# A change to a kernel

A Trainium2 kernel in Tile for eight cores. Each change is traced through the code before it is run; then its result is given, and at the end why.

## The inputs

From the reference program:

~~~python
D_MODEL = 1024
BATCH = 1
SEQ = 128
DEPTH = 1
DEC_BATCH = 1
DEC_SEQ = 2048
PAST_LEN = 128
GRID_W = 64
EPS = 1e-6
A_WIDTH = D_MODEL // 2
A_HEADS = 4
A_DV = A_WIDTH // A_HEADS
A_KWIDTH = A_WIDTH // 2
A_DK = A_KWIDTH // A_HEADS
A_RANK = 16
A_TAU = 16.0
A_CHUNK = 64
B_WIDTH = D_MODEL // 4
B_KSIZE = 31
C_WIDTH = D_MODEL // 4
C_HEADS = 4
C_HEAD_DIM = C_WIDTH // C_HEADS
C_CHUNK = 128
MIX_WIDTH = A_WIDTH + B_WIDTH + C_WIDTH
D_FF = 4 * D_MODEL
N_MOD = 6
IN_SPLITS = (
    A_KWIDTH,
    2 * A_KWIDTH,
    2 * A_KWIDTH + A_WIDTH,
    2 * A_KWIDTH + 2 * A_WIDTH,
    2 * A_KWIDTH + 2 * A_WIDTH + 2 * A_RANK,
    2 * A_KWIDTH + 2 * A_WIDTH + 2 * A_RANK + 2 * B_WIDTH,
)
IN_WIDTH = 2 * A_KWIDTH + 2 * A_WIDTH + 2 * A_RANK + 2 * B_WIDTH + 2 * C_WIDTH
kernel_name = "hybrid_gla_conformer_gmlp_diffusion_step"
_drawn_inputs = setup_float32
def setup_float32(seed: int = 0) -> dict:
    key = jax.random.key(0)
    ks = jax.random.split(key, 32)
    f32 = jnp.float32
    L = DEPTH
    def nrm(k, shape, scale):
        return jax.random.normal(k, shape, f32) * scale
    return {
        "x_prompt": nrm(ks[0], (BATCH, SEQ, D_MODEL), 1.0),
        "x_sample": nrm(ks[1], (DEC_BATCH, DEC_SEQ, D_MODEL), 1.0),
        "c": nrm(ks[2], (DEC_BATCH, D_MODEL), 1.0),
        "state_gla": nrm(ks[3], (DEC_BATCH, DEPTH, 2, A_HEADS, A_DK, A_DV), 1.0),
        "c_ctx": nrm(ks[4], (D_MODEL,), 1.0),
        "w_mod": nrm(ks[5], (L, D_MODEL, N_MOD * D_MODEL), 0.5 * D_MODEL ** -0.5),
        "b_mod": nrm(ks[6], (L, N_MOD * D_MODEL), 0.05),
        "norm1_g": 1.0 + nrm(ks[7], (L, D_MODEL), 0.05),
        "w_in": nrm(ks[8], (L, D_MODEL, IN_WIDTH), D_MODEL ** -0.5),
        "w_a_gate": nrm(ks[9], (L, 2, A_RANK, A_KWIDTH), A_RANK ** -0.5),
        "b_a_gate": nrm(ks[10], (L, 2, A_KWIDTH), 0.5),
        "a_norm_g": 1.0 + nrm(ks[11], (L, A_DV), 0.05),
        "w_dw": nrm(ks[12], (L, B_KSIZE, 1, B_WIDTH), B_KSIZE ** -0.5),
        "b_ln_g": 1.0 + nrm(ks[13], (L, B_WIDTH), 0.05),
        "b_ln_b": nrm(ks[14], (L, B_WIDTH), 0.05),
        "c_ln_g": 1.0 + nrm(ks[15], (L, C_WIDTH), 0.05),
        "c_ln_b": nrm(ks[16], (L, C_WIDTH), 0.05),
        "w_s": nrm(ks[17], (L, C_HEADS, C_CHUNK, C_CHUNK), C_CHUNK ** -0.5),
        "b_s": 1.0 + nrm(ks[18], (L, C_HEADS, C_CHUNK), 0.1),
        "w_out": nrm(ks[19], (L, MIX_WIDTH, D_MODEL), MIX_WIDTH ** -0.5),
        "norm2_g": 1.0 + nrm(ks[20], (L, D_MODEL), 0.05),
        "w_ff1": nrm(ks[21], (L, D_MODEL, D_FF), D_MODEL ** -0.5),
        "w_ff2": nrm(ks[22], (L, D_FF, D_MODEL), D_FF ** -0.5),
        "final_g": 1.0 + nrm(ks[23], (D_MODEL,), 0.05),
    }
def setup_float32(seed=0):
    import zlib
    import numpy as np
    out = dict(_drawn_inputs(seed))
    spreads = {}
    factors = {'state_gla': 8.0,
     'a_norm_g': 6.779,
     'b_ln_g': 8.0,
     'b_ln_b': 8.0,
     'c_ln_g': 8.0,
     'c_ln_b': 8.0,
     'b_s': 5.139,
     'norm2_g': 4.658}
    for name, (base, spread) in spreads.items():
        noise = np.random.default_rng([zlib.crc32(name.encode()), seed]).standard_normal(out[name].shape)
        drawn = base * np.exp(spread * noise) if base else spread * noise
        out[name] = __import__('jax').numpy.asarray(drawn.astype(out[name].dtype))
    for name, factor in factors.items():
        out[name] = (out[name] * factor).astype(out[name].dtype)
    return out
def setup_inputs():
    return {k: jnp.asarray(v).astype(jnp.bfloat16) for k, v in setup_float32(0).items()}
~~~

## The kernel

This version passes the check below. Parts that the changes do not touch are left out, as marked.

~~~python
import concourse.bass as bass
from concourse import mybir
from concourse.replica_groups import get_cc_xor_peer_info
BF = mybir.dt.bfloat16
F32 = mybir.dt.float32
AF = mybir.ActivationFunctionType
ALU = mybir.AluOpType
EPS = 1e-6
NARM = 512
ALL = [list(range(8))]
def input_shard_spec():
    eight = ("core_a", "core_b", "hbm")
    return {
        "x_sample": (None, eight, None),
        "c": (None, eight),
        "c_ctx": (eight,),
        "w_mod": (None, eight, None),
    }
def kernel(tc, ins, outs):
    nc = tc.nc
    PE, ACT, DVE, POOL, SP = nc.tensor, nc.scalar, nc.vector, nc.gpsimd, nc.sync
    y_prompt, y_sample, new_state = outs
    W_IN, W_OUT, W_F1 = 0, 41984, 41984 + 16384
    NOSYNC = mybir.DependencyInfo(mybir.DependencyClass.NoSync, mybir.DependencyReason.SCHED_ONLY)
    SYNC = mybir.DependencyInfo(mybir.DependencyClass.Sync, mybir.DependencyReason.DATA)
    def after(later, earlier, why):
        tc.add_manual_dep(later.ins, earlier.ins.name, SYNC, reason=why)
    with (
        tc.tile_pool(name="wp", bufs=1) as wp,
        tc.tile_pool(name="keep", bufs=1) as kp,
        tc.psum_pool(name="ps", bufs=8) as pp,
    ):
        def ps(shape, dtype=F32, name="ps"):
            return pp.tile(shape, dtype, name=name, tag="ps")
        def kt(shape, dtype, name):
            return kp.tile(shape, dtype, name=name, tag=name)
        mixer = tc.tile_pool(name="mixer", bufs=1)
        mp = mixer.__enter__()
        def mt(shape, dtype, name, bufs=None, tag=None):
            tag = tag or name
            return mp.tile(shape, dtype, name=name, tag=tag) if bufs is None else mp.tile(
                shape, dtype, name=name, tag=tag, bufs=bufs)
        def rstd(out, in_):
            ACT.activation(out=out, in_=in_, func=AF.Ln, bias=epsc[0:out.shape[0], :])
            ACT.activation(out=out, in_=out, func=AF.Exp, scale=-0.5)
# ... lines 46 to 52 left out
        def load(out, in_):
            d = SP.dma_start(out=out, in_=in_)
            if len(stream) >= depth[0]:
                after(d, stream[-depth[0]], "few weight loads in flight")
            elif gate and len(stream):
                after(d, gate[0], "weights behind the first exchange")
            stream.append(d)
        ENG = mybir.EngineType
# ... lines 61 to 66 left out
        wlr = wp.tile([128, 8, 128], BF, name="wlr", offset=W_F1 + 2 * 16384 + 4096)
# ... lines 68 to 74 left out
        wm2 = wp.tile([128, 4096], BF, name="wm2", offset=W_F1 + 16384)
# ... lines 76 to 88 left out
        def vload(eng, key):
            src = ins[key]
            full = src[:] if len(src.shape) == 1 else src[:].flatten()
            o = voff[key]
            dst = vst[0][o:o + vn_[key], :] if o < 58 else vst[1][o - 58:o - 58 + vn_[key], :]
            eng.dma_start(out=dst, in_=full.rearrange("(r p) -> r p", p=128))
# ... lines 95 to 110 left out
        def vec(key, i=0, n=1):
            return vT[:, voff[key] + i:voff[key] + i + n]
        warm = ps([128, 128])
        def keep_warm(n):
            for _ in range(n):
                PE.matmul(warm[:], zt[:], zt[:], start=True, stop=True)
# ... lines 117 to 123 left out
        DVE.tensor_single_scalar(out=chalf[:], in_=cps[:], scalar=0.5, op=ALU.mult)
        scT = mt([128, 2], BF, "scT")
        DVE.scalar_tensor_tensor(out=scT[:], in0=cth[:], scalar=1.0, in1=chalf[:], op0=ALU.add, op1=ALU.mult)
        keep_warm(5)
        def modmm(wm, nch, warm_at=None):
            mps = ps([128, nch, 2])
            for i in range(nch):
                if i == warm_at:
                    keep_warm(6)
                PE.matmul(mps[:, i, :], wm[:, i * 128:(i + 1) * 128], scT[:], start=True, stop=True)
            return mps
        def modx(mps, nch, mine, every):
            gate.append(DVE.tensor_copy(out=mine[:, 0:2 * nch], in_=mps[:].rearrange("p i w -> p (i w)")))
            with tc.collective(replica_groups=ALL, shared_outs=[every[:]], sems=1) as cc:
                (recv,) = cc.sems
                inc = cc.remote_dma_broadcast_einops(every[:], mine[:], remote_sem=recv, repeat="R p f -> S p R f")
                trig.append(cc.last_trigger)
                cc.wait_inc(recv, inc, acquire=[every[:]])
            return every
        def modT(every, nch, base, name):
            total = ps([128, nch, 2])
            for r in range(8):
                PE.matmul(total[:].rearrange("p i w -> p (i w)"), ident[:], every[:, r, 0:2 * nch], start=(r == 0),
                          stop=(r == 7))
            t = kt([128, 2, nch], F32, "mod" + name)
            DVE.tensor_tensor(out=t[:], in0=total[:].rearrange("p i w -> p w i"), op=ALU.add,
                              in1=vec("b_mod", base, nch).unsqueeze(1).to_broadcast([128, 2, nch]))
            return t
# ... lines 152 to 154 left out
        def queue(p):
            if trig:
                tc.add_manual_dep(p.ins, trig[-1].ins.name, NOSYNC, reason="in this order")
            trig.append(p)
        def squares(i):
            for h, sl in enumerate((slice(0, 512), slice(512, 1024))):
                n = xs[i].shape[0]
                junk = mt([n, 512], BF, "junk", bufs=2, tag="lx")
                if h:
                    DVE.tensor_tensor_reduce(out=junk[:], in0=xs[i][:, sl], in1=xs[i][:, sl], scale=1.0 / 1024,
                                             scalar=EPS, op0=ALU.mult, op1=ALU.add, accum_out=ss[0:n, i, 1:2])
                else:
                    ACT.activation(out=junk[:], in_=xs[i][:, sl], func=AF.Square, scale=1.0 / 32,
                                   accum_out=ss[0:n, i, 0:1])
        def rms(i):
            n = xs[i].shape[0]
            queue(POOL.tensor_tensor(out=ss[0:n, i, 0:1], in0=ss[0:n, i, 0:1], in1=ss[0:n, i, 1:2], op=ALU.add))
            queue(POOL.tensor_tensor(out=rs[0:n, i:i + 1], in0=ss[0:n, i, 0:1], in1=mhalf[0:n, :], op=ALU.pow))
        def diag(i, eng=DVE):
            n = xs[i].shape[0]
            d = mt([n, n], BF, f"dg{i}")
            eng.tensor_scalar(out=d[:], in0=ident[0:n, 0:n], scalar1=rs[0:n, i:i + 1], scalar2=None, op0=ALU.mult)
            dg.append(d)
        squares(0)
# ... lines 179 to 193 left out
        def normed(i):
            for k in range(8):
                PE.matmul(xhp[i][k // 4][:, k % 4, :], xs[i][:, k * 128:(k + 1) * 128], dg[i][:], start=(k % 4 == 0),
                          stop=True, skip_group_check=True)
        def staged(i, m, copy):
            copy(out=xh[:, 4 * m:4 * m + 4, i * 128:i * 128 + 128], in_=xhp[i][m][:])
# ... lines 200 to 206 left out
        DVE.tensor_copy(out=vT[:, 0:58], in_=vps0[:, 0:58])
# ... lines 208 to 219 left out
        DVE.scalar_tensor_tensor(out=A1[:], in0=m1[:, :, 8:16], scalar=1.0, op0=ALU.add, op1=ALU.mult,
                                 in1=vec("norm1_g", 0, 8).unsqueeze(1).to_broadcast([128, 2, 8]))
        DVE.tensor_copy(out=xT[:, :, 0:16], in_=vps0[:, 64:192].rearrange("p (k c) -> p k c", c=16))
# ... lines 223 to 227 left out
        for g, (a, b) in groups.items():
# ... lines 229 to 233 left out
            for h in range(8 // kk):
                t = wp.tile([128, kk, b - a], BF, name=f"wi_{g}{h}", offset=o)
                o += kk * (b - a) * 2
                wi[g].append(t)
        def load_win(g):
            a, b = groups[g]
            for h, t in enumerate(wi[g]):
                kk = t.shape[1]
                load(t[:], win[:, h * kk:(h + 1) * kk, a:b])
        def W(g, k, a, b):
            kk = wi[g][0].shape[1]
            return wi[g][k // kk][:, k % kk, a:b]
# ... lines 246 to 269 left out
        s0 = mt([128, 4, 128], BF, "s0")
        sg = ins["state_gla"][0, 0].rearrange("z (hp g) d v -> z hp g d v", g=2)
        wo = []
        f1 = []
        f1s = ins["w_ff1"][0].rearrange("(k p) n -> p k n", p=128)
        def load_f1(j):
            base = W_F1 + j * 16384 if j < 3 else W_IN
            for q in range(4):
                t = wp.tile([128, 8, 256], BF, name=f"f1_{j}{q}", offset=base + q * 4096)
                c0 = j * 1024 + q * 256
                load(t[:], f1s[:, :, c0:c0 + 256])
                f1.append(t)
        def load_wo(q):
            t = wp.tile([128, 2, 1024], BF, name=f"wo{q}", offset=W_OUT + q * 4096)
            load(t[:], ins["w_out"][0].rearrange("(k p) n -> p k n", p=128)[:, 2 * q:2 * q + 2, :])
            wo.append(t)
        def load_rest():
            for z in range(2):
                for hp in range(2):
                    SP.dma_start(out=s0[:, z * 2 + hp, :], in_=sg[z, hp].rearrange("g d v -> (g d) v"))
            for q in range(1, 4):
                load_wo(q)
            load_f1(0)
# ... lines 293 to 315 left out
        one = mt([128, 128], BF, "one")
# ... lines 317 to 340 left out
        def prompt(a, b, x, out, op):
            x = op(out=xpt[:, :, a:b], in0=x, in1=A1[:, 1, :].unsqueeze(2).to_broadcast([128, 8, b - a]), op=ALU.mult)
            y = op(out=out, in0=xpt[:, :, a:b], in1=m1[:, 1, 0:8].unsqueeze(2).to_broadcast([128, 8, b - a]), op=ALU.add)
            return x, y
        prompt(0, 16, xhq[:, :, 0:16], hT[:, :, 0:16], DVE.tensor_tensor)
        half32 = mt([128, 2], F32, "half32")
        DVE.tensor_copy(out=half32[:], in_=half[:])
# ... lines 348 to 352 left out
        DVE.tensor_copy(out=hm[:, 0:1], in_=cmpt[:, 1, bass.ds(7 + pid, 1)])
        DVE.tensor_copy(out=hm[:, 1:2], in_=cmpt[:, 0, bass.ds(pid, 1)])
        for p in prompt(16, 46, xhs[:], xpt[:, :, 16:46], POOL.tensor_tensor):
            queue(p)
        for h in range(2):
            POOL.tensor_scalar(out=hT[:, :, 272 + 15 * h:287 + 15 * h], in0=xpt[:, :, 16 + 15 * h:31 + 15 * h],
                               scalar1=hm[:, h:h + 1], scalar2=None, op0=ALU.mult)
        mod32 = mt([128, 32], BF, "mod32")
        DVE.tensor_tensor(out=mod32[:], in0=ident[:, 0:32], in1=ident[:, 32:64], op=ALU.add)
        for g in range(2, 4):
            DVE.tensor_tensor(out=mod32[:], in0=mod32[:], in1=ident[:, 32 * g:32 * g + 32], op=ALU.add)
        def zT(grp, c0, n=128, b=272):
            p = ps([n, b])
            for k in range(8):
                PE.matmul(p[:], W(grp, k, c0, c0 + n), hT[:, k, 0:b], start=(k == 0), stop=(k == 7))
            return p
        def zown(grp, c0, n):
            p = ps([128, n, 16])
            for i in range(n):
                for k in range(8):
                    PE.matmul(p[:, i, :], W(grp, k, c0 + i * 128, c0 + i * 128 + 128), hT[:, k, 0:16], start=(k == 0),
                              stop=(k == 7))
            return p
        def zN(grp, c, a, b):
            p = ps([128, b - a])
            for k in range(8):
                PE.matmul(p[:], hT[:, k, 16 + c * 128:16 + (c + 1) * 128], W(grp, k, a, b), start=(k == 0),
                          stop=(k == 7))
            return p
# ... lines 382 to 384 left out
        def add(p, g, ks, a, b):
            for k in ks:
                PE.matmul(p[:, a:b], W(g, k, 0, 128), hT[:, k, a:b], start=(k == 0), stop=(k == 7))
# ... lines 388 to 400 left out
        DVE.tensor_copy(out=xT[:, 0:4, 16:272], in_=raws[0][:])
        DVE.tensor_copy(out=kT[:, 0, :], in_=pk0[:])
        lps, la = [], []
        def logits(c):
            lp = ps([128, 512])
            PE.matmul(lp[:], lrT[:, c * 128:(c + 1) * 128], wg[:], start=True, stop=True)
            lps.append(lp)
        logits(0)
        logits(1)
        def log_gate(c):
            lx = mt([128, 512], F32, "lx", bufs=2)
            ACT.activation(out=lx[:], in_=lps[c][:], func=AF.Abs)
            ACT.activation(out=lx[:], in_=lx[:], func=AF.Exp, scale=-1.0)
            ACT.activation(out=lx[:], in_=lx[:], func=AF.Ln, bias=1.0)
            return lx
        def log_gate2(c, lx):
            t = mt([128, 512], BF, f"la{c}")
            DVE.scalar_tensor_tensor(out=t[:], in0=lps[c][:], scalar=0.0, in1=lx[:], op0=ALU.min, op1=ALU.subtract)
            la.append(t)
# ... lines 420 to 422 left out
        DVE.tensor_copy(out=kT[:, 1, :], in_=pk1[:])
        DVE.tensor_copy(out=msg0[:, 0:2, :], in_=kT[:, :, 0:16])
        pvo = zown("v", 0, 4)
        DVE.tensor_copy(out=msg0[:, 2:6, :], in_=pvo[:])
# ... lines 427 to 433 left out
        vN = []
        def vload_(c, p=None):
            p = p or zN("v", c, 0, 512)
            t = mt([128, 512], BF, f"vN{c}")
            DVE.tensor_copy(out=t[:], in_=p[:])
            vN.append(t)
# ... lines 440 to 443 left out
        DVE.tensor_single_scalar(out=cw[:], in_=cwp[:], scalar=0.5, op=ALU.mult)
        dgw = wp.tile([128, 8, 8, 32], BF, name="dgw", offset=W_F1 + 2 * 16384)
# ... lines 446 to 451 left out
        DVE.tensor_copy(out=lrT[0:32, 256:384].rearrange("p (r t) -> p r t", r=8), in_=ev0[0:32, :, 6, :])
# ... lines 453 to 459 left out
        DVE.tensor_tensor(out=cen_d[:], in0=ident[:], in1=cen_o[:], op=ALU.add)
# ... lines 461 to 463 left out
        def cumul(c):
            bp = ps([128, 4, 128])
            for zh in range(4):
                PE.matmul(bp[:, zh, :], la[c][:, zh * 128:(zh + 1) * 128], tri[:, zh // 2, :], start=True, stop=True)
            tp = tot[:, c]
            for zh in range(4):
                PE.matmul(tp[:, zh, :], la[c][:, zh * 128:(zh + 1) * 128], half[:], start=True, stop=True)
            bps.append(bp)
        kd = []
        def grown_k(c):
            e = mt([128, 4, 128], BF, f"en{c}", tag=f"en{c % 2}")
            ACT.activation(out=e[:], in_=bps[c][:], func=AF.Exp, scale=-1.0)
            return e
        def decayed_k(c, e=None):
            e = e or grown_k(c)
            tk = mt([128, 4, 128], BF, f"kd{c}")
            for z in range(2):
                o, e_ = tk[:, 2 * z:2 * z + 2, :], e[:, 2 * z:2 * z + 2, :]
                if c == 2:
                    o, e_ = (t.rearrange("p z (r t) -> p z r t", r=8) for t in (o, e_))
                DVE.tensor_tensor(out=o, in0=e_, op=ALU.mult, in1=kT[:, :, 16 + c * 128:144 + c * 128] if c < 2 else
                                  ev0[:, :, 0:2, :].rearrange("p r f t -> p f r t"))
            kd.append(tk)
# ... lines 487 to 495 left out
            DVE.tensor_tensor(out=es[:, near, zz], in0=et[:, near, zz, 1 - z], in1=et[:, far, zz, z], op=ALU.mult)
            DVE.tensor_copy(out=es[:, far, zz], in_=et[:, far, zz, 1 - z])
        decayed_k(0)
        decayed_k(1)
        def ends(c):
            ke = mt([128, 4, 128], BF, "ke", bufs=2)
            for zh in range(4):
                DVE.tensor_scalar(out=ke[:, zh, :], in0=kd[c][:, zh, :], scalar1=es[:, c, zh:zh + 1], scalar2=None,
                                  op0=ALU.mult)
            return ke
        def turned(ke, copy):
            kp_ = ps([128, 4, 128], BF)
            for zh in range(4):
                PE.transpose(kp_[:, zh, :], ke[:, zh, :], ident[:])
            kn = mt([128, 4, 128], BF, "kn", bufs=2)
            copy(out=kn[:], in_=kp_[:])
            return kn
        def sums(c, kn):
            kv = ps([128, 4, 128])
            for zh in range(4):
                for g in range(2):
                    h = 2 * (zh % 2) + g
                    PE.matmul(kv[g * 64:g * 64 + 64, zh, :], kn[:, zh, g * 64:g * 64 + 64],
                              vN[c][:, h * 128:(h + 1) * 128], start=True, stop=True)
            return kv
        ke0 = ends(0)
        ke1 = ends(1)
        vload_(1, pv1)
        qT = mt([128, 2, 272], BF, "qT")
        def queries(hp):
            p = zT("q", hp * 128)
            ACT.mul(out=qT[:, hp, :], in_=p[:], mul=0.125)
        lx2 = log_gate(2)
        log_gate2(2, lx2)
        queries(0)
        queries(1)
        vTp = mt([128, 4, 128], BF, "vTp")
        DVE.tensor_copy(out=vTp[:].rearrange("p h (r t) -> p r h t", r=8), in_=ev0[:, :, 2:6, :])
        eps_, qd = [], []
        def grown(c):
            ep = mt([128, 4, 128], BF, "ep", bufs=2)
            ACT.activation(out=ep[:], in_=bps[c][:], func=AF.Exp)
            eps_.append(ep)
        def scaled_q(c):
            ep = eps_[c]
            n = 16 if c == 2 else 128
            q0 = 0 if c == 2 else 16 + c * 128
            tq = mt([128, 4, n], BF, f"qd{c}")
            for z in range(2):
                e = ep[:, 2 * z:2 * z + 2, bass.ds(pid * 16, 16)] if c == 2 else ep[:, 2 * z:2 * z + 2, :]
                DVE.tensor_tensor(out=tq[:, 2 * z:2 * z + 2, :], in0=e, in1=qT[:, :, q0:q0 + n], op=ALU.mult)
            qd.append(tq)
        kn0 = turned(ke0, ACT.copy)
        kn1 = turned(ke1, DVE.tensor_copy)
        cumul(2)
        vps1 = ps([128, 128], BF)
        PE.transpose(vps1[:], vst[1][:], ident[:])
        D = mt([128, 2, 4], F32, "D")
        for c in range(2):
            DVE.tensor_tensor(out=D[:, c, :], in0=et[:, c, :, 0], in1=et[:, c, :, 1], op=ALU.mult)
        msg = mt([128, 4, 129], BF, "msg")
        DVE.tensor_tensor(out=msg[:, :, 128], in0=D[:, 0, :], in1=D[:, 1, :], op=ALU.mult)
        buf = mt([128, 1536], F32, "buf", tag="xh")
        spare = mt([128, 2048], BF, "spare", tag="wm1")
        A0s = spare[:, 0:512].rearrange("p (z v) -> p z v", z=4)
        pbs = [zT("glu", 256, 128, 302)]
        grown(0)
        grown(1)
        scaled_q(0)
        scaled_q(1)
        kvs = (sums(0, kn0), sums(1, kn1))
        DVE.tensor_copy(out=vT[:, 58:83], in_=vps1[:, 0:25])
        rsw = ps([128, 2, 128])
        for ct in range(2):
            for g in range(2):
                PE.matmul(rsw[g * 64:g * 64 + 64, ct, :], one[:, 0:64], wsT[:, 2 * ct + g, :], start=True, stop=True)
        bsf = mt([128, 2, 128], F32, "bsf")
        for ct in range(2):
            DVE.scalar_tensor_tensor(out=bsf[:, ct, :], in0=rsw[:, ct, :], scalar=vec("c_ln_b", ct), in1=bsb[:, ct, :],
                                     op0=ALU.mult, op1=ALU.add)
        wso = mt([128, 4, 16], BF, "wso")
        DVE.tensor_copy(out=wso[:], in_=wsT[:, :, bass.ds(pid * 16, 16)])
        bso = mt([128, 2, 16], F32, "bso")
        DVE.tensor_copy(out=bso[:], in_=bsf[:, :, bass.ds(pid * 16, 16)])
        ACT.activation(out=et[:, 2:3], in_=tot[:, 2:3], func=AF.Exp)
        e2 = grown_k(2)
        grown(2)
        for z in range(2):
            near, far = z, 1 - z
            ACT.copy(out=A0s[:, 2 * z:2 * z + 2, :], in_=kvs[near][:, 2 * z:2 * z + 2, :])
            for zh in range(2 * z, 2 * z + 2):
                DVE.scalar_tensor_tensor(out=msg[:, zh, 0:128], in0=A0s[:, zh, :], scalar=et[:, far, zh, 1 - z:2 - z],
                                         in1=kvs[far][:, zh, :], op0=ALU.mult, op1=ALU.add)
        evs = mt([128, 8, 516], BF, "evs")
        with tc.collective(replica_groups=ALL, shared_outs=[evs[:]], sems=1) as cc:
            (recv,) = cc.sems
            inc = cc.remote_dma_broadcast_einops(evs[:], msg[:].rearrange("p a b -> p (a b)"), remote_sem=recv,
                                                 repeat="R p f -> S p R f")
            cc.wait_inc(recv, inc, acquire=[evs[:]])
        vtp = ps([128, 4, 128], BF)
        for h in range(4):
            PE.transpose(vtp[:, h, :], vTp[:, h, :], ident[:])
        vN.append(mt([128, 512], BF, "vN2"))
        DVE.tensor_copy(out=vN[2][:], in_=vtp[:].rearrange("p h c -> p (h c)"))
        for z in range(2):
            zz = slice(2 * z, 2 * z + 2)
            DVE.tensor_copy(out=es[:, 2, zz], in_=et[:, 2, zz, 1 - z])
        decayed_k(2, e2)
        scaled_q(2)
        ke2 = ends(2)
        eD = mt([128, 4], F32, "eD")
        for z in range(2):
            zz = slice(2 * z, 2 * z + 2)
            DVE.tensor_tensor(out=eD[:, zz], in0=D[:, z, zz], in1=et[:, 1 - z, zz, z], op=ALU.mult)
        qs = []
        for c in range(2):
            t = spare[:, 512 * c + 512:512 * c + 1024].rearrange("p (z n) -> p z n", z=4)
            for zh in range(4):
                z = zh // 2
                sc = et[:, z, zh, z:z + 1] if c == z else eD[:, zh:zh + 1]
                POOL.tensor_scalar(out=t[:, zh, :], in0=qd[c][:, zh, :], scalar1=sc, scalar2=None, op0=ALU.mult)
            qs.append(t)
        nc.scalar.preload_act_table_set("gelu_apprx_tanh_and_others")
        ths = []
        for ct in range(2):
            if ct:
                pbs.append(zT("glu", 384, 128, 302))
            pb = pbs[ct]
            th = mt([128, 302], BF, "th", bufs=2)
            ACT.activation(out=th[:], in_=pb[:], func=AF.Tanh, scale=0.5)
            ths.append(th)
        for ct in range(2):
            th = ths[ct]
            pa = zT("glu", ct * 128, 128, 302)
            rowsv = xcpad[:, ct, 0:470].rearrange("p (r s) -> p r s", s=94)[:, 0:4, 15:79]
            sides = xcpad[:, ct, 376:438].rearrange("p (h s) -> p h s", s=31)[:, :, 0:15]
            for o, a, b in ((rowsv, 16, 272), (sides, 272, 302), (xcpad[:, ct, 391:407], 0, 16)):
                i0, i1 = th[:, a:b], pa[:, a:b]
                if b - a > 16:
                    i0, i1 = (t.rearrange("p (r s) -> p r s", s=64 if a == 16 else 15) for t in (i0, i1))
                DVE.scalar_tensor_tensor(out=o, in0=i0, scalar=1.0, in1=i1, op0=ALU.add, op1=ALU.mult)
        xim = wp.tile([128, 8, 472], BF, name="xim", offset=W_F1 + 2 * 16384 + 4096)
        xcd = nc.dram_tensor("xcd", (8, 32, 476), BF)
        SP.dma_start(out=xcd[:].rearrange("(a g) c l -> (g c) a l", a=2), in_=xcpad[:])
        load_wo(0)
        for t in range(4):
            SP.dma_start(out=xim[t * 32:(t + 1) * 32], in_=xcd[:, :, t:t + 472].rearrange("g c l -> c g l"))
        load_rest()
        msko = mt([128, 2, 16], BF, "msko")
        DVE.tensor_copy(out=msko[:], in_=msk[:, :, bass.ds(pid * 16, 16)])
        am = [[None, None] for _ in range(3)]
        def scores(c):
            n = 16 if c == 2 else 128
            m = msko if c == 2 else msk
            aps = [ps([128, 4, n]) for g in range(2)]
            for zh in range(4):
                for g in range(2):
                    sl = slice(g * 64, g * 64 + 64)
                    PE.matmul(aps[g][:, zh, :], kd[c][sl, zh, :], qd[c][sl, zh, :], start=True, stop=True)
            for g in range(2):
                t = mt([128, 4, n], BF, f"am{c}{g}", tag=(("la0", "la1"), ("la2", "en0"), (None, None))[c][g])
                am[c][g] = t
                DVE.tensor_tensor(out=t[:].rearrange("p (z h) n -> p z h n", z=2),
                                  in0=aps[g][:].rearrange("p (z h) n -> p z h n", z=2),
                                  in1=m[:].unsqueeze(2).to_broadcast([128, 2, 2, n]), op=ALU.mult)
        vga = buf[:, 0:768].rearrange("p (c w) -> p c w", c=3)
        vgs = [vga[:, c, :] for c in range(3)]
        mv = mt([128, 3, 2], F32, "mv")
        mine2 = mt([128, 96], BF, "mine2")
        pvg = zown("uv", 256, 2)
        ACT.activation(out=mine2[:, 64:96].rearrange("p (c t) -> p c t", c=2), in_=pvg[:], func=AF.Gelu_apprx_tanh)
        for c in range(2):
            p = zN("uv", c, 256, 512)
            scores(c)
            ACT.activation(out=vgs[c], in_=p[:], func=AF.Gelu_apprx_tanh)
        uT = mt([128, 2, 272], BF, "uT")
        for ct in range(2):
            p = zT("uv", ct * 128)
            if ct == 0:
                scores(2)
            ACT.activation(out=uT[:, ct, :], in_=p[:], func=AF.Gelu_apprx_tanh)
            if ct == 0:
                kn2 = turned(ke2, ACT.copy)
        kv2 = sums(2, kn2)
        Ap = mt([128, 4, 128], BF, "Ap", tag="en1")
        ACT.copy(out=Ap[:], in_=kv2[:])
        ns = new_state[0, 0].rearrange("z (hp g) d v -> z hp g d v", g=2)
        for z in range(2):
            for hp in range(2):
                SP.dma_start(out=ns[z, hp].rearrange("g d v -> (g d) v"), in_=Ap[:, z * 2 + hp, :])
        ub = mt([128, 2, 272], BF, "ub")
        ug = mt([128, 2, 272], BF, "ug", tag="kT")
        mcore = mt([128, 2, 8], F32, "mcore")
        DVE.tensor_copy(out=mcore[:], in_=cmpt[:, :, bass.ds(7 - pid, 8)])
        Wt = mt([128, 9, 4], F32, "Wt")
        Dm = mt([128, 8, 4], F32, "Dm")
        ed = evs[:].rearrange("p r (a b) -> p r a b", b=129)
        for z in range(2):
            zz = slice(2 * z, 2 * z + 2)
            mb = mcore[:, z, :].unsqueeze(2).to_broadcast([128, 8, 2])
            DVE.scalar_tensor_tensor(out=Dm[:, :, zz], in0=ed[:, :, zz, 128], scalar=-1.0, in1=mb, op0=ALU.add,
                                     op1=ALU.mult)
        DVE.tensor_single_scalar(out=Dm[:], in_=Dm[:], scalar=1.0, op=ALU.add)
        for n in range(7):
            j = 6 - n
            DVE.tensor_tensor(out=sfx[:, j, 0:2], in0=sfx[:, j + 1, 0:2], in1=Dm[:, j + 1, 0:2], op=ALU.mult)
            j = 1 + n
            DVE.tensor_tensor(out=sfx[:, j, 2:4], in0=sfx[:, j - 1, 2:4], in1=Dm[:, j - 1, 2:4], op=ALU.mult)
        DVE.tensor_tensor(out=Wt[:, 8, 0:2], in0=sfx[:, 0, 0:2], in1=Dm[:, 0, 0:2], op=ALU.mult)
        DVE.tensor_tensor(out=Wt[:, 8, 2:4], in0=sfx[:, 7, 2:4], in1=Dm[:, 7, 2:4], op=ALU.mult)
        for z in range(2):
            zz = slice(2 * z, 2 * z + 2)
            DVE.tensor_tensor(out=Wt[:, 0:8, zz], in0=sfx[:, 0:8, zz],
                              in1=mcore[:, z, :].unsqueeze(2).to_broadcast([128, 8, 2]), op=ALU.mult)
        ev2 = modx(modmm(wm2, 32), 32, mine2,
                   wp.tile([128, 8, 96], BF, name="every2", offset=W_F1 + 16384 + 8192))
        djs = []
        for j in range(9):
            if j < 4:
                dj = wp.tile([128, 4, 128], BF, name=f"dj{j}", offset=W_F1 + 2 * 16384 + 11648 + j * 1024)
            else:
                dj = mt([128, 4, 128], BF, f"dj{j}", bufs=2, tag=("ke", "ke", "kn", "kn", "ep")[j - 4])
            if j in (2, 5, 8):
                p = POOL.tensor_tensor(out=dj[:], in0=ident[:].unsqueeze(1).to_broadcast([128, 4, 128]),
                                   in1=Wt[:, j, :].unsqueeze(2).to_broadcast([128, 4, 128]), op=ALU.mult)
                queue(p)
            elif j in (4, 6, 7):
                for zh in range(4):
                    ACT.mul(out=dj[:, zh, :], in_=ident[:], mul=Wt[:, j, zh:zh + 1])
            else:
                DVE.tensor_tensor(out=dj[:], in0=ident[:].unsqueeze(1).to_broadcast([128, 4, 128]),
                                  in1=Wt[:, j, :].unsqueeze(2).to_broadcast([128, 4, 128]), op=ALU.mult)
            djs.append(dj)
        rv = mt([128, 3], F32, "rv")
        def moments(c):
            st = mt([128, 6], F32, "st", bufs=2)
            DVE.bn_stats(out=st[:], in_=vgs[c])
            DVE.bn_aggr(out=mv[:, c, :], in_=st[:])
        def rv_of(a, b):
            DVE.tensor_single_scalar(out=rv[:, a:b], in_=mv[:, a:b, 1], scalar=EPS, op=ALU.add)
            p = POOL.tensor_tensor(out=rv[:, a:b], in0=rv[:, a:b], in1=mhalf[:].to_broadcast([128, b - a]), op=ALU.pow)
            queue(p)
        moments(0)
        moments(1)
        rv_of(0, 2)
        han = mt([128, 1], F32, "han")
        DVE.tensor_single_scalar(out=han[:], in_=vec("a_norm_g"), scalar=0.5, op=ALU.mult)
        G = mt([128, 4, 272], BF, "G")
        for h in range(4):
            p = zT("g", h * 128)
            th = mt([128, 272], BF, "th", bufs=2)
            ACT.activation(out=th[:], in_=p[:], func=AF.Tanh, scale=0.5)
            DVE.scalar_tensor_tensor(out=G[:, h, :], in0=th[:], scalar=1.0, in1=p[:], op0=ALU.add, op1=ALU.mult)
            DVE.tensor_scalar(out=G[:, h, :], in0=G[:, h, :], scalar1=han[:], scalar2=None, op0=ALU.mult)
        vns = []
        def vnorm(c):
            vn = mt([128, 256], BF, f"vn{c}")
            DVE.tensor_scalar(out=vn[:], in0=vgs[c], scalar1=mv[:, c, 0:1], scalar2=rv[:, c:c + 1],
                              op0=ALU.subtract, op1=ALU.mult)
            vns.append(vn)
        vnorm(0)
        vnorm(1)
        mixT = kt([128, 8, 272], BF, "mixT")
        ybf = mt([128, 2, 272], BF, "ybf")
        def conv(ct):
            yp = ps([128, 5, 64])
            for q in range(8):
                for g in range(4):
                    xr = xim[:, 4 * ct + g, 0:470].rearrange("p (r s) -> p r s", s=94)[:, :, 4 * q:4 * q + 64]
                    PE.matmul(yp[32 * g:32 * g + 32], dgw[:, 4 * ct + g, q, :], xr, start=(q == 0), stop=(q == 7))
            ypf = yp[:].rearrange("p a b -> p (a b)")
            ACT.copy(out=ybf[:, ct, 16:272], in_=ypf[:, 0:256])
            ACT.copy(out=ybf[:, ct, 0:16], in_=ypf[:, 256:272])
        conv(0)
        conv(1)
        vgp = ps([128, 2, 128], BF)
        vgT = mt([128, 2, 128], BF, "vgT")
        DVE.tensor_copy(out=vgT[:].rearrange("p c (r t) -> p r c t", r=8),
                        in_=ev2[:, :, 64:96].rearrange("p r (c t) -> p r c t", c=2))
        for ct in range(2):
            PE.transpose(vgp[:, ct, :], vgT[:, ct, :], ident[:])
        DVE.tensor_copy(out=vgs[2], in_=vgp[:].rearrange("p c n -> p (c n)"))
        moments(2)
        rv_of(2, 3)
        for ct in range(2):
            p = POOL.tensor_scalar(out=ug[:, ct, :], in0=uT[:, ct, :], scalar1=vec("c_ln_g", ct), scalar2=None, op0=ALU.mult)
            queue(p)
            POOL.tensor_tensor(out=ub[:, ct, 0:16], in0=uT[:, ct, 0:16], in1=bso[:, ct, :], op=ALU.mult)
            POOL.tensor_tensor(out=ub[:, ct, 16:272].rearrange("p (c n) -> p c n", c=2),
                               in0=uT[:, ct, 16:272].rearrange("p (c n) -> p c n", c=2),
                               in1=bsf[:, ct, :].unsqueeze(1).to_broadcast([128, 2, 128]), op=ALU.mult)
        Sb = spare[:, 1536:2048].rearrange("p (z v) -> p z v", z=4)
        def entering(z):
            Sp = ps([128, 2, 128])
            for hp in range(2):
                for j in range(9):
                    zh = 2 * z + hp
                    src = ed[:, j, zh, 0:128] if j < 8 else s0[:, zh, :]
                    PE.matmul(Sp[:, hp, :], djs[j][:, zh, :], src, start=(j == 0), stop=(j == 8))
            ACT.copy(out=Sb[:, 2 * z:2 * z + 2, :], in_=Sp[:])
        entering(0)
        sqc = mt([128, 2, 272], BF, "sqc")
        ycs = mt([128, 2, 272], BF, "ycs")
        for ct in range(2):
            yc = ps([128, 272])
            PE.matmul(yc[:], cen_d[:], ybf[:, ct, :], start=True, stop=False)
            PE.matmul(yc[:], cen_o[:], ybf[:, 1 - ct, :], start=False, stop=True)
            ACT.activation(out=sqc[:, ct, :], in_=yc[:], func=AF.Square)
            DVE.tensor_copy(out=ycs[:, ct, :], in_=yc[:])
        entering(1)
        COL = ((0, 0), (128, 0), (144, 112))
        def roots(n, sq, ones, name):
            v = ps([128, n, 3])
            for i in range(n):
                for o, (a, u) in enumerate(COL):
                    sqs_ = sq(i)
                    for t, x in enumerate(sqs_):
                        PE.matmul(v[:, i, o:o + 1], x[:, a:a + 128], ones[:, 0:1],
                                  start=(i == 0 and o == 0 and t == 0), stop=(t == len(sqs_) - 1),
                                  skip_group_check=True)
            r = mt([128, n, 3], F32, f"rc{name}")
            DVE.tensor_single_scalar(out=r[:], in_=v[:], scalar=EPS, op=ALU.add)
            rb = mt([128, n, 3], BF, f"rb{name}")
            POOL.tensor_tensor(out=rb[:].rearrange("p a b -> p (a b)"), in0=r[:].rearrange("p a b -> p (a b)"),
                               in1=mhalf[:].to_broadcast([128, 3 * n]), op=ALU.pow)
            return rb
        def spread(rb, i):
            p = ps([128, 272])
            for o, (a, u) in enumerate(COL):
                PE.matmul(p[:, a + u:a + 128], rb[:, i, o:o + 1].to_broadcast([128, 128]), ident[:, u:128], start=True,
                          stop=True)
            return p
        vnorm(2)
        rbv = roots(1, lambda i: [sqc[:, ct, :] for ct in range(2)], ones_c, "v")
        m2 = modT(ev2, 32, 16, "2")
        A2 = kt([128, 2, 8], F32, "A2")
        for w in range(2):
            DVE.scalar_tensor_tensor(out=A2[:, w, :], in0=m2[:, w, 16:24], scalar=1.0, in1=vec("norm2_g", 0, 8),
                                     op0=ALU.add, op1=ALU.mult)
        for c in range(3):
            n = 16 if c == 2 else 128
            t0 = 0 if c == 2 else 16 + c * 128
            ww = wso if c == 2 else wsT
            sv = ps([128, 2, n])
            svb = mt([128, 2, n], BF, f"svb{n}", bufs=2)
            for ct in range(2):
                for g in range(2):
                    h = 2 * ct + g
                    PE.matmul(sv[g * 64:g * 64 + 64, ct, :], vns[c][:, h * 64:h * 64 + 64], ww[:, h, :], start=True,
                              stop=True)
            DVE.tensor_tensor(out=svb[:], in0=sv[:], in1=ug[:, :, t0:t0 + n], op=ALU.mult)
            POOL.tensor_tensor(out=mixT[:, 6:8, t0:t0 + n], in0=svb[:], in1=ub[:, :, t0:t0 + n], op=ALU.add)
        sqs, ogs = [], []
        def outputs_in(hp):
            ops = []
            for g in range(2):
                h = 2 * hp + g
                op_ = ps([128, 272])
                for c in (2, 0, 1):
                    t0, n = (0, 16) if c == 2 else (16 + c * 128, 128)
                    for z in range(2):
                        PE.matmul(op_[:, t0:t0 + n], vN[c][:, h * 128:(h + 1) * 128], am[c][g][:, 2 * z + hp, :],
                                  start=(c == 2 and z == 0), stop=False, skip_group_check=True)
                ops.append(op_)
            return ops
        def outputs_across(hp, ops):
            for c in range(2):
                for z in (1 - c, c):
                    zh = 2 * z + hp
                    for S, Q in ((A0s, qd[c]), (Sb, qs[c])) if z != c else ((Sb, qs[c]),):
                        for g in range(2):
                            sl = slice(g * 64, g * 64 + 64)
                            PE.matmul(ops[g][:, 16 + c * 128:144 + c * 128], S[sl, zh, :], Q[sl, zh, :], start=False,
                                      stop=(c == 1 and z == 1), skip_group_check=True)
            for g in range(2):
                sqo = mt([128, 272], BF, "sqo", bufs=4)
                ACT.activation(out=sqo[:], in_=ops[g][:], func=AF.Square)
                og = mt([128, 272], BF, "og", bufs=4)
                DVE.tensor_tensor(out=og[:], in0=ops[g][:], in1=G[:, 2 * hp + g, :], op=ALU.mult)
                sqs.append(sqo)
                ogs.append(og)
        def headroots(hp):
            return roots(2, lambda i: [sqs[2 * hp + i]], ones_dv, f"o{hp}")
        def heads(hp, rb):
            for g in range(2):
                h = 2 * hp + g
                bo = spread(rb, g)
                DVE.tensor_tensor(out=mixT[:, h, :], in0=ogs[h][:], in1=bo[:], op=ALU.mult)
        GRP = ((0, 144), (144, 272))
        wops = {}
        def bank(n, i):
            return divmod(i, 3) if n == 0 else divmod(i + 1, 3) if i > 1 else (0, i)
        def w_out(n, ks):
            a0, b0 = GRP[n]
            for i in range(8):
                g, u = bank(n, i)
                if (n, g) not in wops:
                    wops[n, g] = ps([128, 3, b0 - a0])
                    first = True
                else:
                    first = False
                for k in ks:
                    PE.matmul(wops[n, g][:, u, :], wo[k // 2][:, k % 2, i * 128:(i + 1) * 128],
                              mixT[:, k, a0:b0], start=first, stop=(k == 3), skip_group_check=True)
                    first = False
        outputs_across(0, outputs_in(0))
        bcv = spread(rbv, 0)
        ops1 = outputs_in(1)
        rb0 = headroots(0)
        hgb = mt([128, 4], F32, "hgb")
        DVE.tensor_single_scalar(out=hgb[:], in_=vec("b_ln_g", 0, 4), scalar=0.5, op=ALU.mult)
        tz = mt([128, 2, 272], BF, "tz", tag="qT")
        zhs = []
        for ct in range(2):
            zh_ = mt([128, 272], F32, f"zh{ct}", bufs=2, tag="lx")
            DVE.scalar_tensor_tensor(out=zh_[:], in0=ycs[:, ct, :], scalar=hgb[:, ct:ct + 1], in1=bcv[:], op0=ALU.mult,
                                     op1=ALU.mult)
            zhs.append(zh_)
        outputs_across(1, ops1)
        for ct in range(2):
            ACT.activation(out=tz[:, ct, :], in_=zhs[ct][:], func=AF.Tanh, bias=hgb[:, 2 + ct:3 + ct])
        nc.scalar.preload_act_table_set("natural_log_exp_and_others")
        w_out(1, (6,))
        rb1 = headroots(1)
        w_out(1, (7,))
        for ct in range(2):
            DVE.tensor_scalar(out=zhs[ct][:], in0=zhs[ct][:], scalar1=hgb[:, 2 + ct:3 + ct], scalar2=None, op0=ALU.add)
        heads(0, rb0)
        for ct in range(2):
            DVE.scalar_tensor_tensor(out=mixT[:, 4 + ct, :], in0=tz[:, ct, :], scalar=1.0, in1=zhs[ct][:], op0=ALU.add,
                                     op1=ALU.mult)
        w_out(0, (6,))
        w_out(1, (0,))
        heads(1, rb1)
        w_out(1, (1,))
        depth[0] = 3
        load_f1(1)
        load_f1(2)
        load_f1(3)
        mixer.__exit__(None, None, None)
        with tc.tile_pool(name="late", bufs=1, reuse_waits="tile") as lp_:
            def lt(shape, dtype, name, bufs=None, tag=None):
                tag = tag or name
                return lp_.tile(shape, dtype, name=name, tag=tag) if bufs is None else lp_.tile(
                    shape, dtype, name=name, tag=tag, bufs=bufs)
            f2 = []
            f2s = ins["w_ff2"][0].rearrange("(k p) n -> p k n", p=128)
            for j in range(16):
                if j < 4:
                    t = wp.tile([128, 2, 1024], BF, name=f"f2_{j}", offset=W_IN + 16384 + j * 4096)
                else:
                    t = lt([128, 2, 1024], BF, f"f2_{j}")
                load(t[:], f2s[:, 2 * j:2 * j + 2, :])
                f2.append(t)
            SEG = (((1, 0, 16), (0, 16, 144)), ((0, 144, 272),))
            x1T = lt([128, 8, 272], F32, "x1T")
            h2T = [lt([128, 8, b - a], BF, f"h2T{n}") for n, (a, b) in enumerate(GRP)]
            aT = lt([128, 32, 272], BF, "aT")
            def ff1(n, j0, count=1):
                a0, b0 = GRP[n]
                js = range(j0, j0 + count)
                pj = [ps([128, b0 - a0]) for _ in js]
                for ks in ((0, 2, 1, 3, 4), (7, 6, 5)):
                    for j, p in zip(js, pj):
                        c0 = (j % 2) * 128
                        for k in ks:
                            PE.matmul(p[:], f1[j // 2][:, k, c0:c0 + 128], h2T[n][:, k, :], start=(k == 0),
                                      stop=(k == 5))
                for j, p in zip(js, pj):
                    r = lt([128, b0 - a0], BF, f"r{n}", bufs=3)
                    ACT.activation(out=r[:], in_=p[:], func=AF.Relu)
                    DVE.tensor_tensor(out=aT[:, j, a0:b0], in0=r[:], in1=r[:], op=ALU.mult)
            def residual(n):
                a0, b0 = GRP[n]
                m = 3
                sq = aT[:, 24:32, a0:b0]
                for i in range(8):
                    g, u = bank(n, i)
                    p = wops[n, g][:, u, :]
                    if n == 0 and i % m == 0:
                        i1 = min(i + m, 8)
                        t = lt([128, m, 16], F32, "x1p", bufs=2)
                        DVE.tensor_tensor(out=t[:, 0:i1 - i, :], in0=wops[n, i // m][:, 0:i1 - i, 0:16],
                                          in1=m2[:, 1, i:i1].unsqueeze(2).to_broadcast([128, i1 - i, 16]), op=ALU.mult)
                        POOL.tensor_tensor(out=x1T[:, i:i1, 0:16], in0=t[:, 0:i1 - i, :], in1=xT[:, i:i1, 0:16],
                                           op=ALU.add)
                    for w, a, b in SEG[n][-1:]:
                        DVE.scalar_tensor_tensor(out=x1T[:, i, a:b], in0=p[:, a - a0:b - a0], scalar=m2[:, w, i:i + 1],
                                                 in1=xT[:, i, a:b], op0=ALU.mult, op1=ALU.add)
                    ACT.activation(out=sq[:, i, :], in_=x1T[:, i, a0:b0], func=AF.Square)
                return sq
            def sumsq(n, sq):
                a0, b0 = GRP[n]
                ms2 = ps([128, b0 - a0])
                for i in range(8):
                    PE.matmul(ms2[:], ones_d[:], sq[:, i, :], start=(i == 0), stop=(i == 7))
                rs2 = lt([128, b0 - a0], F32, f"rs2{n}")
                rstd(rs2[:], ms2[:])
                return rs2
            def norm2(n, rs2):
                a0, b0 = GRP[n]
                xns = {}
                def scaled(k, eng=DVE):
                    xns[k] = lt([128, b0 - a0], F32, "xn", bufs=7)
                    eng.tensor_tensor(out=xns[k][:], in0=x1T[:, k, a0:b0], in1=rs2[:], op=ALU.mult)
                def shifted(k):
                    for w, a, b in SEG[n]:
                        o, sc, sh = h2T[n][:, k, a - a0:b - a0], A2[:, w, k:k + 1], m2[:, w, 8 + k:9 + k]
                        i = xns[k][:, a - a0:b - a0]
                        if w or k % 2:
                            (POOL if w or k in (3, 7) else DVE).tensor_scalar(out=o, in0=i, scalar1=sc, scalar2=sh,
                                                                              op0=ALU.mult, op1=ALU.add)
                        else:
                            ACT.activation(out=o, in_=i, func=AF.Identity, scale=sc, bias=sh)
                if n:
                    for k in (3, 7):
                        scaled(k, POOL)
                        shifted(k)
                    for k, u in ((0, 0), (1, None), (2, 2), (4, 1), (6, 4), (5, 6)):
                        scaled(k)
                        if u is not None:
                            shifted(u)
                    shifted(5)
                else:
                    for k in range(8):
                        scaled(k)
                        shifted(k)
            w_out(1, (4, 5))
            w_out(1, (2, 3))
            sqB = residual(1)
            w_out(0, (7, 0, 1))
            rsB = sumsq(1, sqB)
            w_out(0, (4, 5, 2, 3))
# ... lines 1029 to 1033 left out
            rsA = sumsq(0, sqA)
            order.__exit__(None, None, None)
            norm2(0, rsA)
            for j in range(6, 16):
# ... lines 1038 to 1043 left out
            FIN = ((0, 128, 2), (128, 224, 2), (224, 272, 4))
            evY = {}
            for n, (a, q, off) in enumerate(((0, 128, W_F1), (128, 96, W_F1 + 16384), (224, 48, W_F1 + 32768))):
                e = wp.tile([q, 8, 1024], BF, name=f"evY{n}", offset=off)
# ... lines 1048 to 1060 left out
                    def route(r):
                        return get_cc_xor_peer_info(arm.logical - rank + r, r, node_id_4=arm.node_id_4)
# ... lines 1063 to 1075 left out
            for n, (a0, b0, cuts) in enumerate(FIN):
# ... lines 1077 to 1086 left out
                def tail(i, xg):
                    m = 8 // parts
                    PE.transpose(yps[i // m][:, (i % m) * 128:(i % m + 1) * 128], xg[:], ident[:])
                def sums_(sq, start, stop):
                    PE.matmul(ssq[0:width, :], sq[:], ones_d[:, 0:1], start=start, stop=stop, skip_group_check=True)
                def ff2(p, i, j0, j1):
                    for j in range(j0, j1):
                        PE.matmul(p[:], f2[j // 2][:, j % 2, i * 128:(i + 1) * 128], aT[:, j, a0:b0], start=(j == 0),
                                  stop=(j == 31))
# ... lines 1096 to 1101 left out
                for i in range(8):
# ... lines 1103 to 1119 left out
                    xg = xgs[i % len(xgs)]
                    DVE.tensor_scalar(out=xg[:, 0:q], in0=x2[:], scalar1=vec("final_g", i), scalar2=None, op0=ALU.mult)
                    if 0 < i < 7:
                        DVE.tensor_tensor(out=accb[:, 0:q] if i == 6 else acc[:], in0=acc[:], in1=sq[:], op=ALU.add)
# ... lines 1124 to 1134 left out
                for c in [2, 0, 1, 3] if n == 2 else range(2):
# ... lines 1136 to 1140 left out
                    else:
                        DVE.tensor_scalar(out=y[:, c0:c1], in0=yi, scalar1=rs3[0:q, :], scalar2=None, op0=ALU.mult)
                k = max(16 - a0, 0)
                own = [(ys_[a0 + k - 16:b0 - 16], k, q)] + ([(yp_, 0, k)] if k else [])
# ... lines 1145 to 1153 left out
            for case in tc.Switch({ENG.SP: (pid + 7) % 8}, 8):
                if case == 7:
                    for d, f in stores:
                        SP.dma_start(out=d, in_=f)
            last.__exit__(None, None, None)
~~~

## The check

Each version is built for the chip and then run in the instruction-level simulator with its race detector on. The run must end, and the outputs must be finite and agree with the reference within bounds. A version can fail by a data race, a semaphore race, a deadlock, NaN or inf, wrong values, a read of memory that it has not written, or a refusal by the build. The simulator fills memory that was never written with NaN and refuses most reads of bytes that still belong to an earlier tile. Tile gives a tile its slot at its first write; tiles of one tag take their slots in the order in which the code first writes them, while other ready work may be reordered; a deadlock over slots is found when the kernel is built.

## Change 1, to the kernel above

~~~diff
--- before.py
+++ after.py
@@ -647,7 +647,11 @@
         def scores(c):
             n = 16 if c == 2 else 128
             m = msko if c == 2 else msk
-            aps = [ps([128, 4, n]) for g in range(2)]
+            if c == 2:
+                both = ps([128, 2, 4, n])
+                aps = [both[:, g] for g in range(2)]
+            else:
+                aps = [ps([128, 4, n])[:] for g in range(2)]
             for zh in range(4):
                 for g in range(2):
                     sl = slice(g * 64, g * 64 + 64)
@@ -656,7 +660,7 @@
                 t = mt([128, 4, n], BF, f"am{c}{g}", tag=(("la0", "la1"), ("la2", "en0"), (None, None))[c][g])
                 am[c][g] = t
                 DVE.tensor_tensor(out=t[:].rearrange("p (z h) n -> p z h n", z=2),
-                                  in0=aps[g][:].rearrange("p (z h) n -> p z h n", z=2),
+                                  in0=aps[g].rearrange("p (z h) n -> p z h n", z=2),
                                   in1=m[:].unsqueeze(2).to_broadcast([128, 2, 2, n]), op=ALU.mult)
         vga = buf[:, 0:768].rearrange("p (c w) -> p c w", c=3)
         vgs = [vga[:, c, :] for c in range(3)]
@@ -666,13 +670,12 @@
         ACT.activation(out=mine2[:, 64:96].rearrange("p (c t) -> p c t", c=2), in_=pvg[:], func=AF.Gelu_apprx_tanh)
         for c in range(2):
             p = zN("uv", c, 256, 512)
-            scores(c)
             ACT.activation(out=vgs[c], in_=p[:], func=AF.Gelu_apprx_tanh)
         uT = mt([128, 2, 272], BF, "uT")
+        for c in range(3):
+            scores(c)
         for ct in range(2):
             p = zT("uv", ct * 128)
-            if ct == 0:
-                scores(2)
             ACT.activation(out=uT[:, ct, :], in_=p[:], func=AF.Gelu_apprx_tanh)
             if ct == 0:
                 kn2 = turned(ke2, ACT.copy)
@@ -746,13 +749,15 @@
             th = mt([128, 272], BF, "th", bufs=2)
             ACT.activation(out=th[:], in_=p[:], func=AF.Tanh, scale=0.5)
             DVE.scalar_tensor_tensor(out=G[:, h, :], in0=th[:], scalar=1.0, in1=p[:], op0=ALU.add, op1=ALU.mult)
-            DVE.tensor_scalar(out=G[:, h, :], in0=G[:, h, :], scalar1=han[:], scalar2=None, op0=ALU.mult)
         vns = []
         def vnorm(c):
             vn = mt([128, 256], BF, f"vn{c}")
             DVE.tensor_scalar(out=vn[:], in0=vgs[c], scalar1=mv[:, c, 0:1], scalar2=rv[:, c:c + 1],
                               op0=ALU.subtract, op1=ALU.mult)
             vns.append(vn)
+        vgT = mt([128, 2, 128], BF, "vgT")
+        DVE.tensor_copy(out=vgT[:].rearrange("p c (r t) -> p r c t", r=8),
+                        in_=ev2[:, :, 64:96].rearrange("p r (c t) -> p r c t", c=2))
         vnorm(0)
         vnorm(1)
         mixT = kt([128, 8, 272], BF, "mixT")
@@ -769,9 +774,6 @@
         conv(0)
         conv(1)
         vgp = ps([128, 2, 128], BF)
-        vgT = mt([128, 2, 128], BF, "vgT")
-        DVE.tensor_copy(out=vgT[:].rearrange("p c (r t) -> p r c t", r=8),
-                        in_=ev2[:, :, 64:96].rearrange("p r (c t) -> p r c t", c=2))
         for ct in range(2):
             PE.transpose(vgp[:, ct, :], vgT[:, ct, :], ident[:])
         DVE.tensor_copy(out=vgs[2], in_=vgp[:].rearrange("p c n -> p (c n)"))
@@ -871,7 +873,7 @@
                 sqo = mt([128, 272], BF, "sqo", bufs=4)
                 ACT.activation(out=sqo[:], in_=ops[g][:], func=AF.Square)
                 og = mt([128, 272], BF, "og", bufs=4)
-                DVE.tensor_tensor(out=og[:], in0=ops[g][:], in1=G[:, 2 * hp + g, :], op=ALU.mult)
+                DVE.scalar_tensor_tensor(out=og[:], in0=ops[g][:], in1=G[:, 2 * hp + g, :], scalar=han[:], op0=ALU.mult, op1=ALU.mult)
                 sqs.append(sqo)
                 ogs.append(og)
         def headroots(hp):
~~~

### Trace

1. Hunks in order.
 - `scores`: for `c == 2` the two PSUM tiles `[128, 4, 16]` become one tile `both` of `[128, 2, 4, 16]`, with `aps[g] = both[:, g]`. For c = 0, 1 the list holds APs of two separate tiles. Tag `ps`, 8 slots.
 - The multiply's `in0` drops `[:]`, since `aps[g]` is already an AP.
 - Calls: `scores(0)`, `scores(1)`, `scores(2)` now follow both `zN("uv", ...)` products and precede `zT("uv", 0)`. Tags `la0`, `la1`, `la2`, `en0`, `am20`, `am21`.
 - The G loop loses its `DVE.tensor_scalar` by `han`.
 - `vgT` and its copy from `ev2` move ahead of `vnorm(0)`.
 - `outputs_across`: `og` comes from `scalar_tensor_tensor` with `scalar=han[:]`.

2. Shapes of `both`. One partition holds 2 × 4 × 16 fp32 = 128 values = 512 bytes, so it fits one 2 KiB bank and one slot. `both[:, g]` is `[128, 4, 16]`; `aps[g][:, zh, :]` is `[128, 16]` at columns g·64 + zh·16. At g=0, zh=0 that is 0..15; at g=0, zh=3 it is 48..63; at g=1, zh=0 it is 64..79; at g=1, zh=3 it is 112..127. The eight regions are disjoint. The view `"p (z h) n -> p z h n"` with z=2 gives `[128, 2, 2, 16]`, matching `t` and the broadcast `msko`.

3. Accumulate flags: could a `start=True` in one region destroy a neighbour in the same bank? Each matmul is `start=True, stop=True`. The Trainium skill's PSUM page states that `first_mm` clears the written-bits of the whole bank, not the data. No region receives a second, accumulating matmul, so cleared bits change no value. The flags are harmless here.

4. Which part of the array does each matmul use? The line is `PE.matmul(aps[g][:, zh, :], kd[c][sl, zh, :], qd[c][sl, zh, :], ...)` with `sl = slice(g * 64, g * 64 + 64)`.
 - g=0: both operands start at partition 0 and span 64 rows, so the row tile is rows 0..63.
 - g=1: both start at partition 64, so the row tile is rows 64..127.
 - The stationary operand has 128 columns, so each output covers partitions 0..127, all four quadrants.
 
 The loop issues zh=0 g=0, zh=0 g=1, zh=1 g=0, ..., zh=3 g=1. Neighbouring instructions therefore always use opposite row tiles of the same 64-row mode.

5. What orders two such neighbours? Before the change, g=0 wrote one PSUM tile and g=1 another, and two live tiles are in different banks. After it, for c=2, both write `both`, in one bank and in the same four quadrants. The Trainium skill's PSUM page (PSUM — Partial Sum Buffer) states that different row tiles may not access the same bank at the same time and that software must synchronise them. It reports error 1004 at 4 or more fp32 columns per matmul; here there are 16.

6. Does anything printed make zh=0 g=1 wait for zh=0 g=0 to complete? Both are TensorE instructions on one tensor. Tile gives such a pair queue order only, and the row-tile case is exactly where that is not enough. Queue order does not help: the TensorE page says matmuls start and finish in program order, yet matmuls on different row groups run concurrently, about 4 ns apart. No manual dependency, `after(...)`, or semaphore appears in `scores`. The pairs zh=0 to zh=3 therefore overlap in one bank: g=0 writes columns 0..15 while g=1 writes columns 64..79. Disjoint columns do not save them, since a collision is by bank and quadrant. The question of step 5 ends in a PSUM bank conflict.

7. For c = 0 and 1: `aps = [ps([128, 4, n])[:] for g in range(2)]` is two tiles of 4 × 128 × 4 = 2048 bytes each, one full bank apiece. g=0 and g=1 write different banks, so these calls keep the separation. The fault is confined to c = 2.

8. Other row-tiled writes for comparison: `outputs_across` writes `ops[g]` from rows `sl` of the same g, so each bank sees a single 64-row tile. `sums` uses `kn[:, zh, g*64:...]` with all 128 rows and places g in output partitions, which is column tiling with disjoint partitions. Neither is touched by the change.

9. Slot order of tags. `la0`, `la1`, `la2` are last read by `cumul(0..2)`, all earlier. `en0` is held by `e2`, read in `decayed_k(2, e2)`, also earlier. `am00`, `am01`, `am10`, `am11` are still first written in that order, after those readers. `Ap` on `en1` follows. The order of none of these tags reverses.

10. PSUM slots after the move: `pvg`, `zN` c=0, `zN` c=1, four scores tiles, `both`, then `zT`. Each is read by ACT or DVE soon after from inputs already produced: `kd`, `qd`, `msk`, `msko`. Nothing among them needs a later PSUM tile before it is released, so no slot cycle shows. The total falls by one tile.

11. `han` and G. `han` is fp32 `[128, 1]`, written before the G loop and in pool `mixer`, still open at `outputs_across`. The new instruction has one PSUM tensor (`ops[g]`), one SBUF tensor (`G`) and one SBUF pointer scalar at partition 0; the limit of one PSUM tensor input holds. The value is (op · han) · G, the old product in another order, with one bf16 rounding fewer. `sqo` squares `ops[g]` and never used G. Every printed reader of G is this line, so no factor is lost.

12. `vgT` moved. Its source `ev2` is returned by `modx` after `cc.wait_inc(recv, inc, acquire=[every[:]])`, and that call stands above. `vgT` has its own tag and is read by the transposes further down. Its DVE neighbour `vnorm(0)` may wait longer for the exchange, but the sending side needs only `mine2` and `modmm`, both earlier, so no core waits on its own later work.

13. Weighing. Steps 2, 3 and 7 to 12 leave no fault. Steps 4 to 6 leave one: `scores(2)` puts two concurrently running row tiles into one bank with only queue order between them, eight matmuls in alternation, on every core and every schedule that keeps the loop order. The arithmetic would be right if serialised, so the expected first failure is a report of unordered writes to one PSUM bank, not wrong values or a refusal by the build. The forecast is a data race.

Verdict before the run: it fails with a data race (chance of passing: 7 in 100).

### Result

The version failed with a data race.

~~~text
concourse.bass_interp.WorkerRaceCondition: Worker process crashed during simulation: 1 (exit code 1), 2 (exit code 1), 3 (exit code 1), 4 (exit code 1), 5 (exit code 1), 6 (exit code 1), 7 (exit code 1), 8 (exit code 1)
Worker 1 raised bass_rust.PsumBankConflict: PSUM bank conflict (core 0): PE WRITE(ps_936) and the earlier PE WRITE(ps_936) both use PSUM bank 7, partitions 0-31, and nothing orders them: the earlier instruction is PE instruction #748 and engine PE is only synchronized with PE instructions through #682. PSUM collision: two Tensor Engine matmuls from different row tiles (stationary operands at SBUF partitions 0 and 64, tiling mode 64x128) write the same PSUM bank quadrant (partitions 0-127 and 0-127) without ordering. The PE array runs different row tiles of one tiling mode concurrently; on trn2 [cut]
Prior Instruction I-937 :  PE Matmult wait:S[DVE_88]>=97 out=[dt.float32@ps_936_set:[[128, 128], [1, 16]]] in=[dt.bfloat16@qd2_782_set:[[64, 64], [1, 16]], dt.bfloat16@kd2_779_set:[[512, 64], [1, 128]]] start_tensor_calc=True stop_tensor_calc=True tile_size=(64, 128) tile_position=(0, 0) ldweights=False  layer=timed_kernel
Current Instruction I-938 :  PE Matmult out=[dt.float32@ps_936_set+64:[[128, 128], [1, 16]]] in=[dt.bfloat16@qd2_782_set+4096:[[64, 64], [1, 16]], dt.bfloat16@kd2_779_set+32768:[[512, 64], [1, 128]]] start_tensor_calc=True stop_tensor_calc=True tile_size=(64, 128) tile_position=(64, 0) ldweights=False  layer=timed_kernel
Prior Instruction Traceback:
File "kernel.py", line 676, in kernel
scores(c)
File "kernel.py", line 658, in scores
PE.matmul(aps[g][:, zh, :], kd[c][sl, zh, :], qd[c][sl, zh, :], start=True, stop=True)
~~~

## Trying a fix

Steps 4 to 6 found it: I-937 (tile_position (0, 0)) and I-938 (tile_position (64, 0), column 64) both write ps_936 in bank 7. Each row tile needs its own bank, so only the shared `both` goes.

~~~diff
--- before.py
+++ after.py
@@ -648,9 +648,5 @@
             n = 16 if c == 2 else 128
             m = msko if c == 2 else msk
-            if c == 2:
-                both = ps([128, 2, 4, n])
-                aps = [both[:, g] for g in range(2)]
-            else:
-                aps = [ps([128, 4, n])[:] for g in range(2)]
+            aps = [ps([128, 4, n])[:] for g in range(2)]
             for zh in range(4):
                 for g in range(2):
~~~

Two live PSUM tiles never share a bank, so the alternating row tiles of `scores(2)` write apart, as those of `scores(0)` and `scores(1)` do. One more slot of the 8 is used, and six scores tiles now come in a row, each released by its DVE multiply, whose inputs exist already. What could still fail is what the first stop hid: the earlier `vgT` copy or the `og` product. Both trace cleanly, so a pass is likely. Chance of passing: 90 in 100.

The patched version passed the check.

The run confirms that separate tiles for the two row tiles clear the conflict, and that no other check stops the patched version; it was not run on a chip. The patch cures the fault and gives up only the shared tile for c = 2. The moves of `scores` and `vgT` and the `han` product stay. "Each row tile needs its own bank" is one cure: a wait between the writes would also order them.

## Why change 1 failed

The rule is on the Trainium skill's page "PSUM — Partial Sum Buffer": different row tiles may not write one bank at the same time, and software must keep them apart. Before the change, one live tile for each g protected the same `PE.matmul` line. A chip would be expected to raise an error too: that page measured error 1004 at 4 or more fp32 columns per matmul (this kernel on a chip: not run).

The trace in hindsight. The forecast was right. Steps 4 to 6 decided it, and they hold. Step 8's "Neither is touched by the change" holds only for the matmul writes, since the last hunk edits the `og` line inside `outputs_across`, as steps 1 and 11 say. Step 13's "on every core" fits the eight crashed workers, though only worker 1's text is printed. The failing version got through the build, where a deadlock over slots is found, so steps 9 and 10 are right that there is none. Steps 11 and 12 (`han`, `vgT`) are not settled by the failing run; the patched version keeps those edits, the moved `scores` calls included, and passed the check.

To carry over. When a change merges PSUM tiles, check the starting partitions of the matmul operands that write them: outputs from different row tiles of one tiling mode that would share a bank and quadrant need separate banks, or a wait or an explicit drain between them, even where their columns are disjoint.
